# Splitting the second token tile's residual, statistics and normalisation into column halves around the three layer norms, with semaphores recounted

A Trainium2 kernel in raw Bass, reviewed for correctness before it was run.

## The reference

~~~python
import math
import jax, jax.numpy as jnp
from jax import lax
import numpy as np
D_MODEL = 1024
BATCH = 1
SEQ = 256
DEPTH = 2
D_CONV = 256
CONV_WIDTH = 3
D_SSM = 256
SSM_GROUP = 16
N_SSM_GROUPS = D_SSM // SSM_GROUP
SSM_STATE = 64
DT_MIN = 1e-3
DT_MAX = 1e-1
N_Q_HEADS = 8
N_KV_HEADS = 2
HEAD_DIM = 64
D_ATTN = N_Q_HEADS * HEAD_DIM
D_KV = N_KV_HEADS * HEAD_DIM
WINDOW = 128
BLOCK = 128
N_BRANCH = 3
D_FF = 2816
ALPHA = (2 * DEPTH) ** 0.25
BETA = (8 * DEPTH) ** -0.25
LN_EPS = 1e-5
D_IN = 3 * D_CONV + D_SSM + D_ATTN + 2 * D_KV + N_BRANCH * D_MODEL
kernel_name = 'hybrid_gated_conv_s5_swa_macaron_deepnorm'
def layer_norm(x, g, b):
    xf = x.astype(jnp.float32)
    mu = jnp.mean(xf, axis=-1, keepdims=True)
    var = jnp.mean(jnp.square(xf - mu), axis=-1, keepdims=True)
    y = (xf - mu) * lax.rsqrt(var + LN_EPS)
    return (y * g.astype(jnp.float32) + b.astype(jnp.float32)).astype(x.dtype)
def swiglu(x, w_gate, w_up, w_down):
    return (jax.nn.silu(x @ w_gate) * (x @ w_up)) @ w_down
def short_conv_mixer(b_gate, c_gate, h, conv_w, conv_b):
    z = c_gate * h
    kern = conv_w[:, None, :].astype(z.dtype)
    y = lax.conv_general_dilated(z, kern, window_strides=(1,), padding=[(CONV_WIDTH - 1, 0)],
                                 dimension_numbers=('NWC', 'WIO', 'NWC'), feature_group_count=D_CONV)
    return b_gate * (y + conv_b)
def s5_mixer(u, a_re, a_im, log_dt, b_re, b_im, c_re, c_im, d_skip, w_glu):
    f32 = jnp.float32
    bsz, s, _ = u.shape
    uf = u.astype(f32).reshape(bsz, s, N_SSM_GROUPS, SSM_GROUP)
    lr = a_re.astype(f32)
    li = a_im.astype(f32)
    dt = jnp.exp(log_dt.astype(f32))[:, None]
    mag = jnp.exp(lr * dt)
    ang = li * dt
    abar_re = mag * jnp.cos(ang)
    abar_im = mag * jnp.sin(ang)
    nr = abar_re - 1.0
    ni = abar_im
    den = lr * lr + li * li
    coef_re = (nr * lr + ni * li) / den
    coef_im = (ni * lr - nr * li) / den
    br = b_re.astype(f32)
    bi = b_im.astype(f32)
    bbar_re = coef_re[..., None] * br - coef_im[..., None] * bi
    bbar_im = coef_re[..., None] * bi + coef_im[..., None] * br
    bu_re = jnp.einsum('bsgc,gpc->bsgp', uf, bbar_re)
    bu_im = jnp.einsum('bsgc,gpc->bsgp', uf, bbar_im)
    aa_re = jnp.broadcast_to(abar_re, bu_re.shape)
    aa_im = jnp.broadcast_to(abar_im, bu_im.shape)
    def combine(e1, e2):
        a1r, a1i, b1r, b1i = e1
        a2r, a2i, b2r, b2i = e2
        return (a2r * a1r - a2i * a1i,
                a2r * a1i + a2i * a1r,
                a2r * b1r - a2i * b1i + b2r,
                a2r * b1i + a2i * b1r + b2i)
    _, _, xs_re, xs_im = lax.associative_scan(combine, (aa_re, aa_im, bu_re, bu_im), axis=1)
    y = (jnp.einsum('bsgp,gcp->bsgc', xs_re, c_re.astype(f32))
         - jnp.einsum('bsgp,gcp->bsgc', xs_im, c_im.astype(f32)))
    y = y + d_skip.astype(f32).reshape(N_SSM_GROUPS, SSM_GROUP) * uf
    y = jax.nn.gelu(y.reshape(bsz, s, D_SSM))
    y = y * jax.nn.sigmoid(y @ w_glu.astype(f32))
    return y.astype(u.dtype)
def sliding_window_attention(q, k, v, sinks):
    f32 = jnp.float32
    bsz, s, _ = q.shape
    nb = s // BLOCK
    grp = N_Q_HEADS // N_KV_HEADS
    qb = q.astype(f32).reshape(bsz, nb, BLOCK, N_KV_HEADS, grp, HEAD_DIM) * (HEAD_DIM ** -0.5)
    kb = k.astype(f32).reshape(bsz, nb, BLOCK, N_KV_HEADS, HEAD_DIM)
    vb = v.astype(f32).reshape(bsz, nb, BLOCK, N_KV_HEADS, HEAD_DIM)
    pad = ((0, 0), (1, 0), (0, 0), (0, 0), (0, 0))
    kk = jnp.concatenate([jnp.pad(kb, pad)[:, :-1], kb], axis=2)
    vv = jnp.concatenate([jnp.pad(vb, pad)[:, :-1], vb], axis=2)
    scores = jnp.einsum('bnqhgd,bnkhd->bnhgqk', qb, kk)
    qpos = jnp.arange(BLOCK)[:, None] + BLOCK
    kpos = jnp.arange(2 * BLOCK)[None, :]
    diff = qpos - kpos
    band = (diff >= 0) & (diff < WINDOW)
    has_prev = (jnp.arange(nb) > 0)[:, None, None] | (kpos >= BLOCK)[None]
    mask = band[None] & has_prev
    scores = jnp.where(mask[None, :, None, None], scores, -jnp.inf)
    sink = sinks.astype(f32).reshape(N_KV_HEADS, grp)[None, None, :, :, None, None]
    m = jnp.maximum(jnp.max(scores, axis=-1, keepdims=True), sink)
    p = jnp.exp(scores - m)
    probs = p / (jnp.sum(p, axis=-1, keepdims=True) + jnp.exp(sink - m))
    out = jnp.einsum('bnhgqk,bnkhd->bnqhgd', probs, vv)
    return out.reshape(bsz, s, D_ATTN).astype(q.dtype)
def hybrid_mixer(x, w_in, conv_w, conv_b, ssm_a_re, ssm_a_im, ssm_log_dt, ssm_b_re, ssm_b_im,
                 ssm_c_re, ssm_c_im, ssm_d, ssm_w_glu, attn_sinks, w_br_conv, w_br_ssm, w_br_attn, w_out):
    bsz, s, _ = x.shape
    proj = x @ w_in
    widths = [D_CONV, D_CONV, D_CONV, D_SSM, D_ATTN, D_KV, D_KV]
    offs = [int(o) for o in np.cumsum(widths)]
    b_g, c_g, h, u, q, k, v, gates = jnp.split(proj, offs, axis=-1)
    y_conv = short_conv_mixer(b_g, c_g, h, conv_w, conv_b) @ w_br_conv
    y_ssm = s5_mixer(u, ssm_a_re, ssm_a_im, ssm_log_dt, ssm_b_re, ssm_b_im,
                     ssm_c_re, ssm_c_im, ssm_d, ssm_w_glu) @ w_br_ssm
    y_attn = sliding_window_attention(q, k, v, attn_sinks) @ w_br_attn
    g = jax.nn.sigmoid(gates).reshape(bsz, s, N_BRANCH, D_MODEL)
    merged = g[:, :, 0] * y_conv + g[:, :, 1] * y_ssm + g[:, :, 2] * y_attn
    return merged @ w_out
def setup_inputs(seed: int = 0) -> dict:
    key = jax.random.key(seed)
    ks = jax.random.split(key, 32)
    L = DEPTH
    def nrm(k, shape, scale):
        return jax.random.normal(k, shape, jnp.float32) * scale
    def gain(k):
        return 1.0 + nrm(k, (L, D_MODEL), 0.01)
    n_idx = jnp.arange(SSM_STATE, dtype=jnp.float32)
    return {
        'x': nrm(ks[0], (BATCH, SEQ, D_MODEL), 1.0),
        'ffn1_w_gate': nrm(ks[1], (L, D_MODEL, D_FF), D_MODEL ** -0.5),
        'ffn1_w_up': nrm(ks[2], (L, D_MODEL, D_FF), D_MODEL ** -0.5),
        'ffn1_w_down': nrm(ks[3], (L, D_FF, D_MODEL), BETA * D_FF ** -0.5),
        'ln1_g': gain(ks[4]),
        'ln1_b': nrm(ks[5], (L, D_MODEL), 0.01),
        'w_in': nrm(ks[6], (L, D_MODEL, D_IN), D_MODEL ** -0.5),
        'conv_w': nrm(ks[7], (L, CONV_WIDTH, D_CONV), CONV_WIDTH ** -0.5),
        'conv_b': nrm(ks[8], (L, D_CONV), 0.01),
        'ssm_a_re': -0.5 + nrm(ks[9], (L, N_SSM_GROUPS, SSM_STATE), 0.01),
        'ssm_a_im': jnp.pi * n_idx + nrm(ks[10], (L, N_SSM_GROUPS, SSM_STATE), 0.01),
        'ssm_log_dt': jax.random.uniform(ks[11], (L, N_SSM_GROUPS), jnp.float32,
                                         math.log(DT_MIN), math.log(DT_MAX)),
        'ssm_b_re': nrm(ks[12], (L, N_SSM_GROUPS, SSM_STATE, SSM_GROUP), (2 * SSM_GROUP) ** -0.5),
        'ssm_b_im': nrm(ks[13], (L, N_SSM_GROUPS, SSM_STATE, SSM_GROUP), (2 * SSM_GROUP) ** -0.5),
        'ssm_c_re': nrm(ks[14], (L, N_SSM_GROUPS, SSM_GROUP, SSM_STATE), SSM_STATE ** -0.5),
        'ssm_c_im': nrm(ks[15], (L, N_SSM_GROUPS, SSM_GROUP, SSM_STATE), SSM_STATE ** -0.5),
        'ssm_d': nrm(ks[16], (L, D_SSM), 1.0),
        'ssm_w_glu': nrm(ks[17], (L, D_SSM, D_SSM), D_SSM ** -0.5),
        'attn_sinks': nrm(ks[18], (L, N_Q_HEADS), 0.5),
        'w_br_conv': nrm(ks[19], (L, D_CONV, D_MODEL), D_CONV ** -0.5),
        'w_br_ssm': nrm(ks[20], (L, D_SSM, D_MODEL), D_SSM ** -0.5),
        'w_br_attn': nrm(ks[21], (L, D_ATTN, D_MODEL), D_ATTN ** -0.5),
        'w_out': nrm(ks[22], (L, D_MODEL, D_MODEL), BETA * D_MODEL ** -0.5),
        'ln2_g': gain(ks[23]),
        'ln2_b': nrm(ks[24], (L, D_MODEL), 0.01),
        'ffn2_w_gate': nrm(ks[25], (L, D_MODEL, D_FF), D_MODEL ** -0.5),
        'ffn2_w_up': nrm(ks[26], (L, D_MODEL, D_FF), D_MODEL ** -0.5),
        'ffn2_w_down': nrm(ks[27], (L, D_FF, D_MODEL), BETA * D_FF ** -0.5),
        'ln3_g': gain(ks[28]),
        'ln3_b': nrm(ks[29], (L, D_MODEL), 0.01),
    }
def reference(x, ffn1_w_gate, ffn1_w_up, ffn1_w_down, ln1_g, ln1_b, w_in, conv_w, conv_b,
              ssm_a_re, ssm_a_im, ssm_log_dt, ssm_b_re, ssm_b_im, ssm_c_re, ssm_c_im, ssm_d,
              ssm_w_glu, attn_sinks, w_br_conv, w_br_ssm, w_br_attn, w_out, ln2_g, ln2_b,
              ffn2_w_gate, ffn2_w_up, ffn2_w_down, ln3_g, ln3_b):
    for l in range(DEPTH):
        x = layer_norm(ALPHA * x + 0.5 * swiglu(x, ffn1_w_gate[l], ffn1_w_up[l], ffn1_w_down[l]),
                       ln1_g[l], ln1_b[l])
        mix = hybrid_mixer(x, w_in[l], conv_w[l], conv_b[l], ssm_a_re[l], ssm_a_im[l], ssm_log_dt[l],
                           ssm_b_re[l], ssm_b_im[l], ssm_c_re[l], ssm_c_im[l], ssm_d[l], ssm_w_glu[l],
                           attn_sinks[l], w_br_conv[l], w_br_ssm[l], w_br_attn[l], w_out[l])
        x = layer_norm(ALPHA * x + mix, ln2_g[l], ln2_b[l])
        x = layer_norm(ALPHA * x + 0.5 * swiglu(x, ffn2_w_gate[l], ffn2_w_up[l], ffn2_w_down[l]),
                       ln3_g[l], ln3_b[l])
    return x
_drawn_inputs = setup_inputs
def setup_inputs(seed=0):
    import zlib
    import numpy as np
    out = dict(_drawn_inputs(seed))
    spreads = {}
    factors = {'ln1_g': 3.669,
     'ln1_b': 3.439,
     'conv_b': 29.411,
     'ssm_a_re': 64.0,
     'ssm_a_im': 60.688,
     'ssm_log_dt': 62.656,
     'ssm_b_re': 64.0,
     'ssm_b_im': 64.0,
     'ssm_c_re': 64.0,
     'ssm_c_im': 64.0,
     'attn_sinks': 61.76,
     'ln2_g': 3.932,
     'ln2_b': 3.821,
     'ln3_g': 3.776,
     'ln3_b': 3.771}
    for name, (base, spread) in spreads.items():
        noise = np.random.default_rng([zlib.crc32(name.encode()), seed]).standard_normal(out[name].shape)
        drawn = base * np.exp(spread * noise) if base else spread * noise
        out[name] = __import__('jax').numpy.asarray(drawn.astype(out[name].dtype))
    for name, factor in factors.items():
        out[name] = (out[name] * factor).astype(out[name].dtype)
    return out
~~~

## The kernel before

This version passed the check below.

Parts that the change does not touch are left out, as marked.

~~~python
import math
from contextlib import ExitStack
import concourse.bass as bass
from concourse import mybir
F32 = mybir.dt.float32
F32R = mybir.dt.float32r
BF16 = mybir.dt.bfloat16
ALU = mybir.AluOpType
ACT = mybir.ActivationFunctionType
AX = mybir.AxisListType
P = 128
DEPTH, D, SEQ, DFF = 2, 1024, 256, 2816
KC = D // P
NT = SEQ // P
ALPHA = (2 * DEPTH) ** 0.25
EPS = 1e-5
UPPER_FIRST = (4, 5, 6, 7, 0, 1, 2, 3)
SLOTS = 3
CHUNK = 2048
STEPS = DFF // 256
FFN_CHUNKS = 3 * STEPS
PROJ_CHUNKS = 19
MIX_CHUNKS = PROJ_CHUNKS + 8
LAYER_CHUNKS = 2 * FFN_CHUNKS + MIX_CHUNKS
# ... lines 25 to 27 left out
BRANCH = (19, 20, 21, 23)
OUT = (22, 24, 25, 26)
BRANCH_BANKS = ((0, 1, 2), (4, 5, 6), (7, 4, 5), (4, 5, 6))
OFF_B, OFF_C, OFF_H, OFF_U, OFF_Q, OFF_K, OFF_G = 0, 256, 512, 768, 1024, 1536, 1792
HD, HEADS = 64, 8
STATE_TILES = 8
MASKED = -3.0e38
TWO_PI_A = 6.28125
TWO_PI_B = 1.934051513671875e-3
TWO_PI = 2 * math.pi
TWO_PI_C = TWO_PI - TWO_PI_A - TWO_PI_B
ROUND = 1.5 * 2.0 ** 23
DMAS = [1] * LAYER_CHUNKS
for _k in (QA, QB):
    DMAS[MIX0 + _k] = 4
for _k in BRANCH:
    DMAS[MIX0 + _k] = 4
LANDED = [16 * sum(DMAS[_j] for _j in range(_k % SLOTS, _k + 1, SLOTS)) for _k in range(LAYER_CHUNKS)]
LANDED_LAYER = [16 * sum(DMAS[_s::SLOTS]) for _s in range(SLOTS)]
N_LN = 96
ROW_ARE, ROW_AIM, ROW_DT, ROW_CW, ROW_CB, ROW_D, N_SMALL = 0, 16, 32, 48, 60, 64, 68
POOL_LINKS, DVE_LINKS = 76, 56
class Events:
    def __init__(self, sem, layer, before=0, unit=1):
        self.sem, self.layer, self.before, self.unit = sem, layer, before, unit
    def at(self, l, n):
        return l * (self.layer * self.unit) + (n + self.before) * self.unit
class Chain:
    def __init__(self, layer):
        self.layer, self.n, self.base = layer, 0, 0
    def enter(self, l):
        self.before = self.n
        self.base = l * self.layer
    def leave(self):
        assert self.n - self.before == self.layer, (self.n - self.before, self.layer)
    def next(self):
        self.n += 1
        return self.base + self.n
def trunk(nc, x, ffn1_w_gate, ffn1_w_up, ffn1_w_down, ln1_g, ln1_b, w_in, conv_w, conv_b,
          ssm_a_re, ssm_a_im, ssm_log_dt, ssm_b_re, ssm_b_im, ssm_c_re, ssm_c_im, ssm_d,
# ... lines 68 to 70 left out
    with ctx:
        def sb(name, shape, dt=F32):
            return ctx.enter_context(nc.sbuf_tensor(name, shape, dt))
        def overlay(first, second):
            size = [sum(4 * math.prod(shape[1:]) for _, shape, _ in s) for s in (first, second)]
            held, brief = (second, first) if size[1] >= size[0] else (first, second)
            with ExitStack() as own:
                over = [own.enter_context(nc.sbuf_tensor(*a)) for a in brief]
# ... lines 79 to 136 left out
        ps = ctx.enter_context(nc.psum_tensor("ps", [P, 8, 512], F32))
        acc = ps[:, 0:4, :].rearrange("p (t h) n -> p t h n", t=NT)
        def sem(name):
            return ctx.enter_context(nc.semaphore(name))
        x_landed, small_landed, out_stored = sem("x_landed"), sem("small_landed"), sem("out_stored")
        landed = [sem(f"landed{s}") for s in range(SLOTS)]
        layer_landed = Events(sem("layer_landed"), 7, unit=16)
        glu_landed = Events(sem("glu_landed"), 1, unit=16)
        zeros_made = Events(sem("zeros_made"), 1)
        gb_landed = Events(sem("gb_landed"), 6, unit=16)
        consts_made = sem("consts_made")
        rows_made, pro_tp, pro_small = (
            sem("rows_made"), sem("pro_tp"), sem("pro_small"))
        hi_made = Events(sem("hi_made"), LAYER_CHUNKS)
        lo_made = Events(sem("lo_made"), LAYER_CHUNKS, before=SLOTS)
        used = Events(sem("used"), LAYER_CHUNKS, before=SLOTS)
        silu_made = Events(sem("silu_made"), 2 * STEPS)
        h_made = Events(sem("h_made"), 2 * STEPS)
        h_hi = Events(sem("h_hi"), 2 * STEPS)
        h_lo = Events(sem("h_lo"), 2 * STEPS)
        res_made = Events(sem("res_made"), 3 * NT)
        var_made = Events(sem("var_made"), 3 * NT)
        rstd_made = Events(sem("rstd_made"), 3 * NT)
        xn_made = Events(sem("xn_made"), 3 * NT)
        tp_made = Events(sem("tp_made"), 3 * NT, before=NT)
        tp_upper = Events(sem("tp_upper"), 3, before=1)
        xTf_dve = Events(sem("xTf_dve"), 3, before=NT)
        xTf_act = Events(sem("xTf_act"), 3 * NT, before=NT)
        x_hi = Events(sem("x_hi"), 3 * 3, before=3)
        x_lo = Events(sem("x_lo"), 3 * 3, before=3)
        x_made = Events(sem("x_made"), 3 * NT)
        acc_done = Events(sem("acc_done"), 3)
        ax_made = Events(sem("ax_made"), 3 * NT, before=NT)
        in_made = Events(sem("in_made"), 1)
        state_act = Events(sem("state_act"), 4)
        state_dve = Events(sem("state_dve"), 2)
        coef_made = Events(sem("coef_made"), 2)
        cur_made = Events(sem("cur_made"), 1)
        bblk_made = Events(sem("bblk_made"), 1)
        bcT_done = Events(sem("bcT_done"), 1)
        bcT_made = Events(sem("bcT_made"), 1)
        rot_made = Events(sem("rot_made"), 1)
        kT_done = Events(sem("kT_done"), 1)
        kz_made = Events(sem("kz_made"), 1)
        proj_read = Events(sem("proj_read"), PROJ_CHUNKS)
        scores_done = Events(sem("scores_done"), 2)
        s_made = Events(sem("s_made"), 2)
        negm_made = Events(sem("negm_made"), 1)
        exp_made = Events(sem("exp_made"), 1)
        rden_made = Events(sem("rden_made"), 1)
# ... lines 187 to 215 left out
        dve_chain, pool_chain = sem("dve_chain"), sem("pool_chain")
        def cols(slot):
            return slot[:, :].rearrange("p (c n) -> p c n", c=KC)
        def wide(slot):
            return slot[:, :].rearrange("p (c n) -> p c n", c=2)
        block = ctx.enter_context(nc.Block())
        @block.sync
        def _(sp):
            sp.dma_start(res[:, :, :], x[0].rearrange("(t p) d -> p t d", p=P)).then_inc(x_landed, 16)
            sp.sem_inc(lo_made.sem, SLOTS)
            sp.sem_inc(used.sem, SLOTS)
            def load(l, k, parts, slot=None):
                slot = k % SLOTS if slot is None else slot
                sp.wait_ge(lo_made.sem, lo_made.at(l, k - SLOTS + 1))
                sp.sem_inc(carried, 1)
                for dst, src in parts(raw[slot]):
                    sp.dma_start(dst, src).then_inc(landed[slot], 16)
            def at_layer(w, l):
                return w[bass.ds(l, 1)].rearrange("a r n -> (a r) n")
# ... lines 235 to 309 left out
            for t in range(NT):
                sp.wait_ge(x_made.sem, x_made.at(DEPTH - 1, 2 * NT + t + 1))
                sp.dma_start(out[0, t * P:t * P + P, :], res[:, t, :]).then_inc(out_stored, 16)
            sp.wait_ge(out_stored, 16 * NT)
        @block.tensor
        def _(pe):
            mm = nc.tensor.matmul
            def take(l, k):
                pe.wait_ge(lo_made.sem, lo_made.at(l, k + 1))
            def project(slot, bank, l=None, fresh=None):
                h, w = cols(w_hi[slot]), cols(w_lo[slot])
                for m in range(2):
                    o = ps[:, bank, m * SEQ:m * SEQ + SEQ]
                    for i, c in enumerate(UPPER_FIRST):
                        if fresh is not None and m == 0 and c in (4, 0):
                            pe.wait_ge(x_lo.sem, x_lo.at(l, 3 * fresh - (1 if c else 0)))
                        n = slice(m * P, m * P + P)
                        mm(o, h[:, c, n], xT[:, c, 0, :], start=i == 0, stop=False)
                        mm(o, h[:, c, n], xT[:, c, 1, :], start=False, stop=False)
                        last = mm(o, w[:, c, n], xT[:, c, 0, :], start=False, stop=i == KC - 1)
                last.then_inc(used.sem, 1)
            def accumulate(slot, buf, start=False, stop=False, tiles=range(NT)):
                h, w = wide(w_hi[slot]), wide(w_lo[slot])
                for t in tiles:
                    for c in range(2):
                        tok = slice(t * P, t * P + P)
                        for left, right, first in ((rows_hi, h, True), (rows_hi, w, False), (rows_lo, h, False)):
                            for n in range(2):
                                last = mm(acc[:, t, n, :], left[:, buf, c, tok], right[:, c, n * 512:n * 512 + 512],
                                          start=start and first and c == 0, stop=stop and left is rows_lo and c == 1,
                                          skip_group_check=True)
                return last
            def both_done(last):
                last.then_inc(used.sem, 1)
            def transposes(l, norm, t, src):
                b = 6 - 2 * t
                for c in UPPER_FIRST:
                    last = nc.tensor.transpose(ps[:, b + c // 4, (c % 4) * P:(c % 4) * P + P],
                                               src[:, t, c * P:c * P + P], ident[:, :])
                    if t and c == KC - 1:
                        last.then_inc(tp_upper.sem, 1)
                last.then_inc(tp_made.sem, 1)
            def open_acc(l, n):
                pe.wait_ge(res_made.sem, res_made.at(l, n))
                for t in range(NT):
                    for h in range(2):
                        mm(acc[:, t, h, :], zero_b[:, 0:P], zero_b[:, :], start=True, stop=False,
                           skip_group_check=True)
            def ffn(l, f, norm):
                k0, s0 = FFN0[f], f * STEPS
                take(l, k0)
                project(0, 4, l, norm)
                take(l, k0 + 1)
                project(1, 5)
                def step(i):
                    take(l, k0 + i * 3 - 1)
                    pe.wait_ge(silu_made.sem, silu_made.at(l, s0 + i))
                    project(2, 4)
                    take(l, k0 + i * 3)
                    pe.wait_ge(h_made.sem, h_made.at(l, s0 + i))
                    project(0, 5)
                    take(l, k0 + i * 3 + 1)
                    pe.wait_ge(h_lo.sem, h_lo.at(l, s0 + i))
                with pe.Fori(1, STEPS - 1) as i:
                    step(i)
                    accumulate(1, 0).then_inc(used.sem, 1)
                step(STEPS - 1)
                accumulate(1, 0, tiles=(0,))
                take(l, k0 + FFN_CHUNKS - 1)
                pe.wait_ge(h_lo.sem, h_lo.at(l, s0 + STEPS))
                accumulate(2, 1, stop=True, tiles=(0,)).then_inc(acc_done.sem, 1)
                accumulate(1, 0, tiles=(1,)).then_inc(used.sem, 1)
                both_done(accumulate(2, 1, stop=True, tiles=(1,)))
            def norm_transposes(l, norm):
                for t in range(NT):
                    pe.wait_ge(xn_made.sem, xn_made.at(l, norm * NT + t + 1))
                    transposes(l, norm, t, res)
            pe.wait_ge(x_landed, 16)
            pe.wait_ge(consts_made, 1)
            for t in range(NT):
                transposes(0, 0, t, res)
            pe.wait_ge(rows_made, 1)
            pe.wait_ge(small_landed, 16 * 12)
            nc.tensor.transpose(ps[:, 0, 0:N_LN], ln_rows, ident[0:N_LN, 0:N_LN])
            nc.tensor.transpose(ps[:, 0, P:P + N_SMALL], small_rows, ident[0:N_SMALL, 0:N_SMALL]).then_inc(pro_tp, 1)
            pe.wait_ge(pro_small, 1)
            for t in range(NT):
                for h in range(2):
                    mm(acc[:, t, h, :], zero_b[:, 0:P], zero_b[:, :], start=True, stop=False, skip_group_check=True)
            with pe.Fori(0, DEPTH) as l:
                ffn(l, 0, 0)
                norm_transposes(l, 0)
                def chunk(k):
                    take(l, MIX0 + k)
                    if k >= 2:
                        pe.wait_ge(proj_read.sem, proj_read.at(l, k - 1))
                    if k != KV:
                        project((MIX0 + k) % SLOTS, 4 + k % 2)
                def project_kv(slot):
                    h, w = cols(w_hi[slot]), cols(w_lo[slot])
                    for t in range(NT):
                        o = ps[:, 2 + t, 0:SEQ]
                        tok = slice(t * P, t * P + P)
                        for i, c in enumerate(UPPER_FIRST):
                            if t == 0 and i == 0:
                                pe.wait_ge(x_lo.sem, x_lo.at(l, 1))
                            elif t and c in (4, 0):
                                pe.wait_ge(x_lo.sem, x_lo.at(l, 2 if c else 3))
                            mm(o, xT[:, c, 0, tok], h[:, c, :], start=i == 0, stop=False)
                            mm(o, xT[:, c, 0, tok], w[:, c, :], start=False, stop=False)
                            last = mm(o, xT[:, c, 1, tok], h[:, c, :], start=False, stop=i == KC - 1)
                    last.then_inc(used.sem, 1)
                def input_states(q):
                    if q >= 1:
# ... lines 424 to 429 left out
                def output_states(q):
# ... lines 431 to 437 left out
                    last.then_inc(c_done.sem, 1)
                def transpose_probs(S, parts, g0, first):
                    for g in range(parts):
                        if g0 + g >= 2:
# ... lines 442 to 448 left out
                def attend(blk):
                    pe.wait_ge(pT_made.sem, pT_made.at(l, 4 if blk else 6))
                    for m in range(4):
                        terms = [(j, kb) for j in range(2) for kb in range(blk + 1)]
# ... lines 453 to 524 left out
                def branch(j):
# ... lines 526 to 528 left out
                    for b, (y, kc, yc) in enumerate(((y_cs, (0, 1), 0), (y_cs, (2, 3), 0), (y_attn, (4, 5, 6, 7), 4))):
                        if j == 0:
                            y_lo = (yc_lo, ys_lo, ya_lo)[b]
                            pe.wait_ge(y_lo.sem, y_lo.at(l, 2 if b == 2 else 1))
                        elif j == 1 and b < 2:
                            pe.wait_ge(proj_read.sem, proj_read.at(l, PROJ_CHUNKS))
                        elif j == 2 and b:
                            pe.wait_ge(br_read.sem, br_read.at(l, 3 + b))
                        elif j == 3:
                            pe.wait_ge(br_read.sem, br_read.at(l, 8 if b == 0 else 9))
                        for m in range(2):
                            o = ps[:, BRANCH_BANKS[j][b], m * SEQ:m * SEQ + SEQ]
                            n = slice(m * P, m * P + P)
                            for c in kc:
                                mm(o, h[:, c, n], y[:, c - yc, 0, :], start=c == kc[0], stop=False)
                                mm(o, h[:, c, n], y[:, c - yc, 1, :], start=False, stop=False)
                                last = mm(o, w[:, c, n], y[:, c - yc, 0, :], start=False, stop=c == kc[-1])
                    last.then_inc(used.sem, 1)
                def output(j, tiles=range(NT)):
                    k = MIX0 + OUT[j]
                    take(l, k)
                    pe.wait_ge(sum_lo.sem, sum_lo.at(l, j + 1))
                    return accumulate(k % SLOTS, j % 2, start=j == 0, stop=j == 3, tiles=tiles)
                branch(0)
                branch(1)
                branch(2)
                pe.wait_ge(br_read.sem, br_read.at(l, 3))
                output(0).then_inc(used.sem, 1)
                branch(3)
                output(1).then_inc(used.sem, 1)
                output(2, (0,))
                output(3, (0,)).then_inc(acc_done.sem, 1)
                output(2, (1,)).then_inc(used.sem, 1)
                both_done(output(3, (1,)))
                norm_transposes(l, 1)
                open_acc(l, 2 * NT)
                ffn(l, 1, 2)
                norm_transposes(l, 2)
                open_acc(l, 3 * NT)
        @block.scalar
        def _(sc_):
            act_ = nc.scalar.activation
            def split(l, k, slot=None, land=None):
                s = k % SLOTS if slot is None else slot
                n = LANDED[k] if land is None else land
                sc_.wait_ge(landed[s], l * LANDED_LAYER[s] + n)
                sc_.wait_ge(used.sem, used.at(l, k - SLOTS + 1))
                nc.scalar.copy(w_hi[s][:, :], raw[s][:, :]).then_inc(hi_made.sem, 1)
            def silu(l, n, k):
                sc_.wait_ge(used.sem, used.at(l, k + 1))
                act_(act[:, :, :], ps[:, 4, :].rearrange("p (m t) -> p m t", m=2), ACT.Silu).then_inc(silu_made.sem, 1)
            def hidden_hi(l, n, k, buf=0):
                sc_.wait_ge(h_made.sem, h_made.at(l, n))
                sc_.wait_ge(used.sem, used.at(l, k + 1))
                nc.scalar.copy(rows_hi[:, buf], hid[:, :, :]).then_inc(h_hi.sem, 1)
            def discretise(l):
                sc_.wait_ge(in_made.sem, in_made.at(l, 1))
# ... lines 586 to 589 left out
                act_(st_cur[:, 2], sc[:, 2, :], ACT.Sin).then_inc(state_act.sem, 1)
                act_(sc[:, 3, :], sc[:, 2, :], ACT.Sin, scale=0.5).then_inc(state_act.sem, 1)
            def ffn(l, f, ahead):
                k0, s0 = FFN0[f], f * STEPS
# ... lines 594 to 613 left out
            def x_split(ks, t):
                tok = slice(t * P, t * P + P)
                nc.scalar.copy(xT[:, ks, 0, tok], xTf[:, ks, tok]).then_inc(x_hi.sem, 1)
            def norm(l, n0, norm_):
                for t in range(NT):
                    n = norm_ * NT + t + 1
                    if t:
                        sc_.wait_ge(tp_upper.sem, tp_upper.at(l, norm_ + 1))
                    else:
                        sc_.wait_ge(tp_made.sem, tp_made.at(l, n))
# ... lines 624 to 629 left out
                    x_split(slice(4 * t, KC), t)
                sc_.wait_ge(xTf_dve.sem, xTf_dve.at(l, norm_ + 1))
                x_split(slice(0, 4), 1)
            dma = nc.scalar.dma_start
# ... lines 634 to 656 left out
            with sc_.Fori(0, DEPTH) as l:
# ... lines 658 to 663 left out
                def read(k, dst):
                    sc_.wait_ge(used.sem, used.at(l, MIX0 + k + 1))
                    nc.scalar.copy(dst, bank(k).rearrange("p (m t) -> p m t", m=2)).then_inc(proj_read.sem, 1)
                def gate(k):
                    sc_.wait_ge(used.sem, used.at(l, MIX0 + k + 1))
                    g = k - GATE0
                    act_(gates[:, g // 4, 2 * (g % 4):2 * (g % 4) + 2, :], bank(k).rearrange("p (m t) -> p m t", m=2),
# ... lines 671 to 688 left out
                split(l, MIX0 + 2)
                sc_.wait_ge(used.sem, used.at(l, MIX0 + KV + 1))
                kv = ps[:, 2:4, 0:SEQ]
                nc.scalar.copy(k_tok, kv[:, :, 0:P])
# ... lines 693 to 771 left out
                def sum_hi_(j):
                    sc_.wait_ge(sum_made.sem, sum_made.at(l, j + 1))
                    if j >= 2:
                        sc_.wait_ge(used.sem, used.at(l, MIX0 + OUT[j - 2] + 1))
                    nc.scalar.copy(rows_hi[:, j % 2], hid[:, :, :]).then_inc(sum_hi.sem, 1)
                split(l, MIX0 + 22)
                sum_hi_(0)
# ... lines 779 to 791 left out
        def _(pool):
# ... lines 793 to 813 left out
            for t in range(NT):
                nc.gpsimd.tensor_scalar(ax[:, t, :], res[:, t, :], ALPHA, None, ALU.mult).then_inc(ax_made.sem, 1)
            def norm(l, norm_):
                for t in range(NT):
                    pool.wait_ge(var_made.sem, var_made.at(l, norm_ * NT + t + 1))
                    tt(rstd[:, t:t + 1], veps[:, t:t + 1], mhalf[:, :], ALU.pow).then_inc(rstd_made.sem, 1)
                pool.wait_ge(gb_landed.sem, gb_landed.at(l, 2 * norm_ + 2))
                for t in range(NT):
                    pool.wait_ge(tp_made.sem, tp_made.at(l, norm_ * NT + t + 1))
                    tt(res[:, t, :], res[:, t, :], gb[:, 0, :], ALU.mult).then_inc(pool_chain, 1)
                    pool.wait_ge(pool_chain, links.next())
                    tt(res[:, t, :], res[:, t, :], gb[:, 1, :], ALU.add).then_inc(x_made.sem, 1)
                for t in range(NT):
                    pool.wait_ge(x_made.sem, x_made.at(l, norm_ * NT + t + 1))
                    tt(ax[:, t, :], res[:, t, :], alpha[:, :].to_broadcast([P, D]), ALU.mult).then_inc(ax_made.sem, 1)
            with pool.Fori(0, DEPTH) as l:
                links.enter(l)
                pool.wait_ge(cur_made.sem, cur_made.at(l, 1))
                n = 1
                while n < SEQ:
                    k = min(STATE_TILES, 512 // n)
                    for t in range(0, STATE_TILES, k):
# ... lines 836 to 844 left out
                        pool.wait_ge(pool_chain, links.next())
                        tt(rot_c[:, tl, n:2 * n], t0, t1, ALU.subtract).then_inc(pool_chain, 1)
                        pool.wait_ge(pool_chain, links.next())
                        tt(t0, s, cn, ALU.mult).then_inc(pool_chain, 1)
                        pool.wait_ge(pool_chain, links.next())
                        tt(t1, c, sn, ALU.mult).then_inc(pool_chain, 1)
                        pool.wait_ge(pool_chain, links.next())
                        tt(rot_s[:, tl, n:2 * n], t0, t1, ALU.add).then_inc(pool_chain, 1)
                        pool.wait_ge(pool_chain, links.next())
                    n *= 2
                pool.sem_inc(rot_made.sem, 1)
                norm(l, 0)
                def turn_in(q):
# ... lines 858 to 863 left out
                    if q:
                        pool.wait_ge(c_done.sem, c_done.at(l, q))
                    tt(sw[:, 1], tp[:, 0], tp[:, 1], ALU.subtract).then_inc(wim_made.sem, 1)
                def turn_out(q):
                    tl = slice(2 * q, 2 * q + 2)
# ... lines 869 to 872 left out
                    pool.wait_ge(pool_chain, links.next())
                    tt(sw[:, 1], tp[:, 0], tp[:, 1], ALU.add).then_inc(xim_made.sem, 1)
                def normalise(S, blk, n):
                    tt(S[:, :, :], S[:, :, :], rden[:, blk, :].rearrange("p (h o) -> p h o", o=1)
                       .to_broadcast([P, HEADS, n]), ALU.mult).then_inc(probs_made.sem, 1)
# ... lines 878 to 893 left out
        def _(dve):
# ... lines 895 to 897 left out
            def f32(t):
                return t.bitcast(F32)
            def rest(l, k, slot=None):
                s = k % SLOTS if slot is None else slot
                dve.wait_ge(hi_made.sem, hi_made.at(l, k + 1))
                tt(w_lo[s][:, :], raw[s][:, :], f32(w_hi[s][:, :]), ALU.subtract).then_inc(lo_made.sem, 1)
            def hidden(l, n, k, waits=True):
                dve.wait_ge(used.sem, used.at(l, k + 1))
                if waits:
                    dve.wait_ge(h_lo.sem, h_lo.at(l, n - 1))
                dve.wait_ge(silu_made.sem, silu_made.at(l, n))
                tt(hid[:, :, :], act[:, :, :], ps[:, 5, :].rearrange("p (m t) -> p m t", m=2), ALU.mult
                   ).then_inc(h_made.sem, 1)
            def hidden_lo(l, n, buf=0):
                dve.wait_ge(h_hi.sem, h_hi.at(l, n))
                tt(rows_lo[:, buf], hid[:, :, :], f32(rows_hi[:, buf]), ALU.subtract).then_inc(h_lo.sem, 1)
            def ffn(l, f, ahead, early=None, late=None):
                k0, s0 = FFN0[f], f * STEPS
# ... lines 916 to 924 left out
                    rest(l, k0 + i * 3 + 2, 2)
                    hidden(l, s0 + 1 + i, k0 + i * 3)
                    if not last:
                        rest(l, k0 + i * 3 + 3, 0)
                step(1, False)
                if early:
                    early()
                with dve.Fori(2, STEPS - 1) as i:
                    step(i, False)
                if late:
                    late()
                step(STEPS - 1, True)
                hidden_lo(l, s0 + STEPS, 1)
            def x_rest(l, n, ks, t):
                dve.wait_ge(x_hi.sem, x_hi.at(l, n))
                tok = slice(t * P, t * P + P)
                tt(xT[:, ks, 1, tok], xTf[:, ks, tok], f32(xT[:, ks, 0, tok]), ALU.subtract).then_inc(x_lo.sem, 1)
            def norm(l, norm_, k, scale):
                def normalised(t):
                    if t:
                        dve.wait_ge(used.sem, used.at(l, k + 1))
                    else:
                        dve.wait_ge(acc_done.sem, acc_done.at(l, norm_ + 1))
                    dve.wait_ge(ax_made.sem, ax_made.at(l, norm_ * NT + t + 1 - NT))
                    stt(res[:, t, :], ps[:, 2 * t:2 * t + 2, :].rearrange("p b n -> p (b n)"), scale, ax[:, t, :],
                        ALU.mult, ALU.add).then_inc(res_made.sem, 1)
                    dve.wait_ge(res_made.sem, res_made.at(l, norm_ * NT + t + 1))
                    for h in range(2):
                        last = nc.vector.bn_stats(bnst[:, t, h, :], res[:, t, h * 512:h * 512 + 512])
                    last.then_inc(dve_chain, 1)
                    dve.wait_ge(dve_chain, links.next())
                    dve.sem_inc(carried, 1)
                    nc.vector.bn_aggr(mv[:, t, :], bnst[:, t, :, :]).then_inc(dve_chain, 1)
                    dve.wait_ge(dve_chain, links.next())
                    ts(veps[:, t:t + 1], mv[:, t, 1:2], EPS, None, ALU.add).then_inc(var_made.sem, 1)
                    dve.wait_ge(rstd_made.sem, rstd_made.at(l, norm_ * NT + t + 1))
                    ts(res[:, t, :], res[:, t, :], mv[:, t, 0:1], rstd[:, t:t + 1], ALU.subtract, ALU.mult
                       ).then_inc(xn_made.sem, 1)
                normalised(0)
                normalised(1)
                x_rest(l, norm_ * 3 + 1, slice(0, KC), 0)
                dve.wait_ge(tp_made.sem, tp_made.at(l, norm_ * NT + 2))
                for c in range(4):
                    last = ts(xTf[:, c, P:2 * P], ps[:, 4, c * P:c * P + P],
                              ln_cur[:, 2 * norm_, c:c + 1], ln_cur[:, 2 * norm_ + 1, c:c + 1], ALU.mult, ALU.add)
                last.then_inc(xTf_dve.sem, 1)
                x_rest(l, norm_ * 3 + 2, slice(4, KC), 1)
                x_rest(l, norm_ * 3 + 3, slice(0, 4), 1)
            for t in range(NT):
                dve.wait_ge(tp_made.sem, tp_made.at(0, t + 1 - NT))
                copy(xTf[:, 0:4, t * P:t * P + P], ps[:, 6 - 2 * t, :].rearrange("p (c n) -> p c n", c=4)
                     ).then_inc(xTf_dve.sem, 1)
                x_rest(0, t - 2, slice(4 * t, KC), t)
            x_rest(0, 0, slice(0, 4), 1)
            dve.wait_ge(small_landed, 16 * 12)
            for g in range(2):
                last = copy(small_rows[ROW_DT:ROW_DT + 16, g * HD:g * HD + HD], dt_rows[:, g:g + 1].to_broadcast([16, HD]))
            last.then_inc(rows_made, 1)
# ... lines 983 to 986 left out
            with dve.Fori(0, DEPTH) as l:
# ... lines 988 to 997 left out
                def discretise():
# ... lines 999 to 1006 left out
                    dve.wait_ge(dve_chain, after(tt(sc[:, 4, :], li, sc[:, 0, :], ALU.mult)))
                    dve.wait_ge(dve_chain, after(ts(sc[:, 5, :], sc[:, 4, :], 1.0 / TWO_PI, ROUND, ALU.mult, ALU.add)))
                    dve.wait_ge(dve_chain, after(ts(sc[:, 5, :], sc[:, 5, :], ROUND, None, ALU.subtract)))
                    for part in (TWO_PI_A, TWO_PI_B, TWO_PI_C):
                        dve.wait_ge(dve_chain, after(
                            stt(sc[:, 4, :], sc[:, 5, :], -part, sc[:, 4, :], ALU.mult, ALU.add)))
                    ts(sc[:, 2, :], sc[:, 4, :], 3.1415925, -3.1415925, ALU.min, ALU.max).then_inc(state_dve.sem, 1)
                    tt(sc[:, 5, :], lr, lr, ALU.mult)
                    dve.wait_ge(dve_chain, after(tt(sc[:, 6, :], li, li, ALU.mult)))
                    dve.wait_ge(dve_chain, after(tt(sc[:, 5, :], sc[:, 5, :], sc[:, 6, :], ALU.add)))
                    dve.wait_ge(dve_chain, after(nc.vector.reciprocal(sc[:, 4, :], sc[:, 5, :])))
                    dve.wait_ge(state_act.sem, state_act.at(l, 4))
                    dve.wait_ge(dve_chain, after(tt(sc[:, 5, :], sc[:, 3, :], sc[:, 3, :], ALU.mult)))
                    dve.wait_ge(dve_chain, after(ts(cos, sc[:, 5, :], -2.0, 1.0, ALU.mult, ALU.add)))
                    copy(rot_c[:, :, 0], cos)
                    copy(rot_s[:, :, 0], sin).then_inc(cur_made.sem, 1)
                    tt(sc[:, 6, :], mag, sin, ALU.mult)
                    dve.wait_ge(dve_chain, after(tt(sc[:, 5, :], mag, cos, ALU.mult)))
                    dve.wait_ge(dve_chain, after(ts(sc[:, 5, :], sc[:, 5, :], 1.0, None, ALU.subtract)))
                    for o, a, b, op in ((coef_r, 5, 6, ALU.add), (coef_i, 6, 5, ALU.subtract)):
                        tt(sc[:, 0, :], sc[:, a, :], lr, ALU.mult)
# ... lines 1028 to 1032 left out
                def input_matrices():
                    nc.vector.memset(b_blk[:, :, :, :], 0.0)
                    nc.vector.memset(bTz[:, :, :, :], 0.0).then_inc(zeros_made.sem, 1)
                    dve.wait_ge(coef_made.sem, coef_made.at(l, 2))
                    dve.wait_ge(layer_landed.sem, layer_landed.at(l, 7))
# ... lines 1038 to 1055 left out
                def turn_in(q):
# ... lines 1057 to 1063 left out
                    if q:
                        dve.wait_ge(c_done.sem, c_done.at(l, q))
                    tt(sw[:, 0], td[:, 0], td[:, 1], ALU.add).then_inc(dve_chain, 1)
                    dve.wait_ge(dve_chain, links.next())
                def scan(q):
# ... lines 1069 to 1075 left out
                def turn_out(q):
# ... lines 1077 to 1080 left out
                    dve.wait_ge(dve_chain, links.next())
                    tt(sw[:, 0], td[:, 0], td[:, 1], ALU.subtract).then_inc(xre_made.sem, 1)
                def scaled_scores(S, n, bank, keys):
                    dve.wait_ge(scores_done.sem, scores_done.at(l, n))
                    k = keys.stop - keys.start
                    band = mask[:, keys].rearrange("p (o k) -> p o k", o=1).to_broadcast([P, HEADS, k])
                    src = ps[:, bank:bank + HEADS * k // 512, :].rearrange("p b (h k) -> p (b h) k", k=k)
                    stt(S[:, :, :], src, HD ** -0.5, band, ALU.mult, ALU.add).then_inc(s_made.sem, 1)
                def attn_rest(n, blk):
                    dve.wait_ge(ya_hi.sem, ya_hi.at(l, n))
                    tok = slice(blk * P, blk * P + P)
                    tt(y_attn[:, :, 1, tok], ps[:, 3, :].rearrange("p (m q) -> p m q", m=4),
                       f32(y_attn[:, :, 0, tok]), ALU.subtract).then_inc(ya_lo.sem, 1)
                def branch_sum(j):
                    dve.wait_ge(used.sem, used.at(l, MIX0 + BRANCH[j] + 1))
                    if j:
                        dve.wait_ge(sum_lo.sem, sum_lo.at(l, j))
# ... lines 1098 to 1101 left out
                    dve.wait_ge(br_read.sem, br_read.at(l, 3 * j + 2))
                    tt(hid[:, :, :], hid[:, :, :], act[:, :, :], ALU.add).then_inc(dve_chain, 1)
                    dve.wait_ge(dve_chain, links.next())
                    tt(act[:, :, :], g[:, 2], y[2], ALU.mult).then_inc(br_read.sem, 1)
                    dve.wait_ge(br_read.sem, br_read.at(l, 3 * j + 3))
                    tt(hid[:, :, :], hid[:, :, :], act[:, :, :], ALU.add).then_inc(sum_made.sem, 1)
                def sum_rest(j):
                    dve.wait_ge(sum_hi.sem, sum_hi.at(l, j + 1))
                    tt(rows_lo[:, j % 2], hid[:, :, :], f32(rows_hi[:, j % 2]), ALU.subtract).then_inc(sum_lo.sem, 1)
                def lo(k):
                    rest(l, MIX0 + k)
# ... lines 1113 to 1118 left out
                lo(6)
                nc.vector.tensor_reduce(mx[:, 0, :], S0[:, :, :], AX.X, ALU.max).then_inc(dve_chain, 1)
                dve.wait_ge(dve_chain, links.next())
                both = sinks[:, :].rearrange("p (o h) -> p o h", o=1).to_broadcast([P, 2, HEADS])
                tt(mx[:, :, :], mx[:, :, :], both, ALU.max).then_inc(dve_chain, 1)
                dve.wait_ge(dve_chain, links.next())
                ts(negm[:, :, :], mx[:, :, :], -1.0, None, ALU.mult).then_inc(dve_chain, 1)
                dve.wait_ge(dve_chain, links.next())
                tt(esink[:, :, :], both, negm[:, :, :], ALU.add).then_inc(negm_made.sem, 1)
                lo(7)
                lo(8)
# ... lines 1130 to 1201 left out
_INPUTS = ["x", "ffn1_w_gate", "ffn1_w_up", "ffn1_w_down", "ln1_g", "ln1_b", "w_in", "conv_w", "conv_b",
# ... lines 1203 to 1205 left out
def kernel(**inputs):
# ... lines 1207 to 1211 left out
    for name in _INPUTS:
        a = np.ascontiguousarray(inputs[name])
        arrays[f"in_{name}"] = a
        args.append(nc.dram_tensor(f"in_{name}", a.shape, mybir.dt.from_np(a.dtype), kind="ExternalInput").ap())
    args.append(nc.dram_tensor("out", (1, SEQ, D), F32, kind="ExternalOutput").ap())
# ... lines 1217 to 1219 left out
~~~

## The change

The change shortens the serial tail at each layer norm. For the second token tile, TensorE finishes the left 512 output columns (bank 2) before the right 512 (bank 3) and signals between them, so VectorE forms the left residual and its statistics while TensorE is still accumulating the right half. The normalised tile is then written upper half first, and the transposes of its upper chunks start before the lower half is ready. `acc_done`, `xn_made` and `DVE_LINKS` are recounted to match.

~~~diff
--- before.py
+++ after.py
@@ -45,9 +45,9 @@
 LANDED = [16 * sum(DMAS[_j] for _j in range(_k % SLOTS, _k + 1, SLOTS)) for _k in range(LAYER_CHUNKS)]
 LANDED_LAYER = [16 * sum(DMAS[_s::SLOTS]) for _s in range(SLOTS)]
 N_LN = 96
 ROW_ARE, ROW_AIM, ROW_DT, ROW_CW, ROW_CB, ROW_D, N_SMALL = 0, 16, 32, 48, 60, 64, 68
-POOL_LINKS, DVE_LINKS = 76, 56
+POOL_LINKS, DVE_LINKS = 76, 59
 class Events:
     def __init__(self, sem, layer, before=0, unit=1):
         self.sem, self.layer, self.before, self.unit = sem, layer, before, unit
     def at(self, l, n):
@@ -156,17 +156,17 @@
         h_lo = Events(sem("h_lo"), 2 * STEPS)
         res_made = Events(sem("res_made"), 3 * NT)
         var_made = Events(sem("var_made"), 3 * NT)
         rstd_made = Events(sem("rstd_made"), 3 * NT)
-        xn_made = Events(sem("xn_made"), 3 * NT)
+        xn_made = Events(sem("xn_made"), 3 * 3)
         tp_made = Events(sem("tp_made"), 3 * NT, before=NT)
         tp_upper = Events(sem("tp_upper"), 3, before=1)
         xTf_dve = Events(sem("xTf_dve"), 3, before=NT)
         xTf_act = Events(sem("xTf_act"), 3 * NT, before=NT)
         x_hi = Events(sem("x_hi"), 3 * 3, before=3)
         x_lo = Events(sem("x_lo"), 3 * 3, before=3)
         x_made = Events(sem("x_made"), 3 * NT)
-        acc_done = Events(sem("acc_done"), 3)
+        acc_done = Events(sem("acc_done"), 3 * 2)
         ax_made = Events(sem("ax_made"), 3 * NT, before=NT)
         in_made = Events(sem("in_made"), 1)
         state_act = Events(sem("state_act"), 4)
         state_dve = Events(sem("state_dve"), 2)
@@ -327,24 +327,29 @@
                         mm(o, h[:, c, n], xT[:, c, 0, :], start=i == 0, stop=False)
                         mm(o, h[:, c, n], xT[:, c, 1, :], start=False, stop=False)
                         last = mm(o, w[:, c, n], xT[:, c, 0, :], start=False, stop=i == KC - 1)
                 last.then_inc(used.sem, 1)
-            def accumulate(slot, buf, start=False, stop=False, tiles=range(NT)):
+            def accumulate(slot, buf, start=False, stop=False, tiles=range(NT), halves=((0, 1),)):
                 h, w = wide(w_hi[slot]), wide(w_lo[slot])
                 for t in tiles:
-                    for c in range(2):
-                        tok = slice(t * P, t * P + P)
-                        for left, right, first in ((rows_hi, h, True), (rows_hi, w, False), (rows_lo, h, False)):
-                            for n in range(2):
-                                last = mm(acc[:, t, n, :], left[:, buf, c, tok], right[:, c, n * 512:n * 512 + 512],
-                                          start=start and first and c == 0, stop=stop and left is rows_lo and c == 1,
-                                          skip_group_check=True)
+                    for half in halves:
+                        for c in range(2):
+                            tok = slice(t * P, t * P + P)
+                            for left, right, first in ((rows_hi, h, True), (rows_hi, w, False), (rows_lo, h, False)):
+                                for n in half:
+                                    last = mm(acc[:, t, n, :], left[:, buf, c, tok], right[:, c, n * 512:n * 512 + 512],
+                                              start=start and first and c == 0,
+                                              stop=stop and left is rows_lo and c == 1, skip_group_check=True)
+                        if half == (0,):
+                            last.then_inc(acc_done.sem, 1)
                 return last
-            def both_done(last):
-                last.then_inc(used.sem, 1)
-            def transposes(l, norm, t, src):
+            def transposes(l, norm, t, src, fresh=True):
                 b = 6 - 2 * t
                 for c in UPPER_FIRST:
+                    if fresh and c == 4:
+                        pe.wait_ge(xn_made.sem, xn_made.at(l, norm * 3 + t + 1))
+                    elif fresh and t and c == 0:
+                        pe.wait_ge(xn_made.sem, xn_made.at(l, norm * 3 + 3))
                     last = nc.tensor.transpose(ps[:, b + c // 4, (c % 4) * P:(c % 4) * P + P],
                                                src[:, t, c * P:c * P + P], ident[:, :])
                     if t and c == KC - 1:
                         last.then_inc(tp_upper.sem, 1)
@@ -378,17 +383,16 @@
                 take(l, k0 + FFN_CHUNKS - 1)
                 pe.wait_ge(h_lo.sem, h_lo.at(l, s0 + STEPS))
                 accumulate(2, 1, stop=True, tiles=(0,)).then_inc(acc_done.sem, 1)
                 accumulate(1, 0, tiles=(1,)).then_inc(used.sem, 1)
-                both_done(accumulate(2, 1, stop=True, tiles=(1,)))
+                accumulate(2, 1, stop=True, tiles=(1,), halves=((0,), (1,))).then_inc(used.sem, 1)
             def norm_transposes(l, norm):
                 for t in range(NT):
-                    pe.wait_ge(xn_made.sem, xn_made.at(l, norm * NT + t + 1))
                     transposes(l, norm, t, res)
             pe.wait_ge(x_landed, 16)
             pe.wait_ge(consts_made, 1)
             for t in range(NT):
-                transposes(0, 0, t, res)
+                transposes(0, 0, t, res, fresh=False)
             pe.wait_ge(rows_made, 1)
             pe.wait_ge(small_landed, 16 * 12)
             nc.tensor.transpose(ps[:, 0, 0:N_LN], ln_rows, ident[0:N_LN, 0:N_LN])
             nc.tensor.transpose(ps[:, 0, P:P + N_SMALL], small_rows, ident[0:N_SMALL, 0:N_SMALL]).then_inc(pro_tp, 1)
@@ -543,13 +547,13 @@
                                 mm(o, h[:, c, n], y[:, c - yc, 0, :], start=c == kc[0], stop=False)
                                 mm(o, h[:, c, n], y[:, c - yc, 1, :], start=False, stop=False)
                                 last = mm(o, w[:, c, n], y[:, c - yc, 0, :], start=False, stop=c == kc[-1])
                     last.then_inc(used.sem, 1)
-                def output(j, tiles=range(NT)):
+                def output(j, tiles=range(NT), halves=((0, 1),)):
                     k = MIX0 + OUT[j]
                     take(l, k)
                     pe.wait_ge(sum_lo.sem, sum_lo.at(l, j + 1))
-                    return accumulate(k % SLOTS, j % 2, start=j == 0, stop=j == 3, tiles=tiles)
+                    return accumulate(k % SLOTS, j % 2, start=j == 0, stop=j == 3, tiles=tiles, halves=halves)
                 branch(0)
                 branch(1)
                 branch(2)
                 pe.wait_ge(br_read.sem, br_read.at(l, 3))
@@ -558,9 +562,9 @@
                 output(1).then_inc(used.sem, 1)
                 output(2, (0,))
                 output(3, (0,)).then_inc(acc_done.sem, 1)
                 output(2, (1,)).then_inc(used.sem, 1)
-                both_done(output(3, (1,)))
+                output(3, (1,), ((0,), (1,))).then_inc(used.sem, 1)
                 norm_transposes(l, 1)
                 open_acc(l, 2 * NT)
                 ffn(l, 1, 2)
                 norm_transposes(l, 2)
@@ -939,30 +943,43 @@
                 dve.wait_ge(x_hi.sem, x_hi.at(l, n))
                 tok = slice(t * P, t * P + P)
                 tt(xT[:, ks, 1, tok], xTf[:, ks, tok], f32(xT[:, ks, 0, tok]), ALU.subtract).then_inc(x_lo.sem, 1)
             def norm(l, norm_, k, scale):
-                def normalised(t):
-                    if t:
-                        dve.wait_ge(used.sem, used.at(l, k + 1))
-                    else:
-                        dve.wait_ge(acc_done.sem, acc_done.at(l, norm_ + 1))
+                def residual(t, ns):
                     dve.wait_ge(ax_made.sem, ax_made.at(l, norm_ * NT + t + 1 - NT))
-                    stt(res[:, t, :], ps[:, 2 * t:2 * t + 2, :].rearrange("p b n -> p (b n)"), scale, ax[:, t, :],
-                        ALU.mult, ALU.add).then_inc(res_made.sem, 1)
-                    dve.wait_ge(res_made.sem, res_made.at(l, norm_ * NT + t + 1))
-                    for h in range(2):
-                        last = nc.vector.bn_stats(bnst[:, t, h, :], res[:, t, h * 512:h * 512 + 512])
-                    last.then_inc(dve_chain, 1)
+                    at = slice(512 * ns.start, 512 * ns.stop)
+                    return stt(res[:, t, at], ps[:, 2 * t + ns.start:2 * t + ns.stop, :].rearrange("p b n -> p (b n)"),
+                               scale, ax[:, t, at], ALU.mult, ALU.add)
+                def stats(t, h):
+                    return nc.vector.bn_stats(bnst[:, t, h, :], res[:, t, h * 512:h * 512 + 512])
+                def deviation(t):
                     dve.wait_ge(dve_chain, links.next())
                     dve.sem_inc(carried, 1)
                     nc.vector.bn_aggr(mv[:, t, :], bnst[:, t, :, :]).then_inc(dve_chain, 1)
                     dve.wait_ge(dve_chain, links.next())
                     ts(veps[:, t:t + 1], mv[:, t, 1:2], EPS, None, ALU.add).then_inc(var_made.sem, 1)
                     dve.wait_ge(rstd_made.sem, rstd_made.at(l, norm_ * NT + t + 1))
-                    ts(res[:, t, :], res[:, t, :], mv[:, t, 0:1], rstd[:, t:t + 1], ALU.subtract, ALU.mult
+                def normalise(t, at):
+                    ts(res[:, t, at], res[:, t, at], mv[:, t, 0:1], rstd[:, t:t + 1], ALU.subtract, ALU.mult
                        ).then_inc(xn_made.sem, 1)
-                normalised(0)
-                normalised(1)
+                dve.wait_ge(acc_done.sem, acc_done.at(l, 2 * norm_ + 1))
+                residual(0, slice(0, 2)).then_inc(res_made.sem, 1)
+                dve.wait_ge(res_made.sem, res_made.at(l, norm_ * NT + 1))
+                stats(0, 0)
+                stats(0, 1).then_inc(dve_chain, 1)
+                deviation(0)
+                normalise(0, slice(0, D))
+                dve.wait_ge(acc_done.sem, acc_done.at(l, 2 * norm_ + 2))
+                residual(1, slice(0, 1)).then_inc(dve_chain, 1)
+                dve.wait_ge(dve_chain, links.next())
+                stats(1, 0)
+                dve.wait_ge(used.sem, used.at(l, k + 1))
+                residual(1, slice(1, 2)).then_inc(res_made.sem, 1)
+                dve.wait_ge(res_made.sem, res_made.at(l, norm_ * NT + 2))
+                stats(1, 1).then_inc(dve_chain, 1)
+                deviation(1)
+                normalise(1, slice(D // 2, D))
+                normalise(1, slice(0, D // 2))
                 x_rest(l, norm_ * 3 + 1, slice(0, KC), 0)
                 dve.wait_ge(tp_made.sem, tp_made.at(l, norm_ * NT + 2))
                 for c in range(4):
                     last = ts(xTf[:, c, P:2 * P], ps[:, 4, c * P:c * P + P],
~~~

## The check

The check is the build for the chip, then a run in the instruction-level simulator with its race detector on. The run must end, and the outputs must be finite and agree with the reference within bounds. The ways it can end:

A. it passes
B. a data race: two accesses to the same memory (SBUF, PSUM or DRAM) that nothing orders, a PSUM bank conflict among them
C. a semaphore race: a wait that different increments can meet, or an increment or clear that is not ordered with a wait and can change what the wait sees
D. deadlock or hang: instructions wait on each other for ever, whether the build finds the cycle, the simulator stops, or the run times out
E. NaN or inf turns up in an output or on the way
F. wrong values: finite, but they differ from the reference by more than the check allows
G. a read of memory that was never written or still holds another tile's data, or an access out of bounds
H. the build refuses the kernel: no space, an operand or instruction that the hardware rules do not allow, or a check of the builder such as low-precision accumulation
I. the chip stops the program with an error

## The review, before the run

**PSUM banks 2 and 3 (most exposed).** `acc` maps tile 1, half 0 to bank 2 and half 1 to bank 3. With `halves=((0,), (1,))`, TensorE issues six matmuls into bank 2. The last of them (`rows_lo`, `c == 1`) has `stop` and increments `acc_done`; six matmuls into bank 3 follow. VectorE's `residual(1, slice(0, 1))` reads `ps[:, 2:3, :]`, so the overlapping accesses are in different banks. The PSUM page of the Trainium skill makes the bank and quadrant the unit of collision, so this is legal. `residual(1, slice(1, 2))` still waits for `used.at(l, k + 1)`, attached to the final bank 3 matmul. Earlier chunks into bank 2 precede the signal in TensorE order.

**Bank reuse.** `open_acc` waits for `res_made`, whose second increment per norm is on the right-half residual, after the left one has completed. Before the mixer reuses banks 0 to 3, TensorE has waited for the third `xn_made` in `transposes`, which follows both residuals.

**`acc_done`.** Each norm gets one increment from tile 0 and one from the `half == (0,)` branch. The default `(0, 1)` does not match that branch, so other calls add nothing. That is 6 per layer against `3 * 2`, with waits at `2 * norm_ + 1` and `+ 2`. TensorE is the only source.

**`xn_made`.** There is one increment for tile 0 and two for tile 1, so 9 per layer against `3 * 3`. `UPPER_FIRST` starts at 4, so tile 0 waits for +1. Tile 1 waits for +2 at `c == 4` and +3 at `c == 0`. `normalise` writes upper, then lower, which matches. The prologue passes `fresh=False`.

**`dve_chain`.** Per norm the increments are `stats(0, 1)`, the aggregate, the left residual, `stats(1, 1)` and the aggregate. That is 5 where there were 4. Three norms add 3, so 56 becomes 59 and the assertion in `leave` holds. Each increment is waited for before the next is issued.

**VectorE read after write.** The left residual reaches `stats(1, 0)` through `dve_chain`, and the right residual reaches `stats(1, 1)` through `res_made`. `stats(1, 0)` has no increment of its own. It precedes `stats(1, 1)` on the same engine, whose increment `deviation` awaits; the old pair of `bn_stats` relied on the same order. `mv` and `rstd` are awaited before both normalise calls.

**Earlier write of `res[:, 1, 0:512]`.** It no longer waits for `used`. The previous readers of `res` itself on other engines are Pool and the transposes. `ax_made` covers Pool, and in its `norm` Pool itself waited for `tp_made`, so both are closed there; before norm 0 of the first layer the transposes are covered by `acc_done`, whose increment is on a later matmul of TensorE.

**Transposes against normalise.** TensorE reads columns 512 to 1023 while VectorE writes 0 to 511, which is disjoint. `tp_upper` now comes before the lower half is normalised, but ScalarE reads only bank 5 from it. Pool rewrites `res[:, 1, :]` only after the full `tp_made`.

**Deadlock.** Neither new wait closes a cycle. TensorE finishes both halves without needing VectorE's norm, and VectorE's two normalise calls do not wait for TensorE.

**Shapes and numerics.** A one-bank slice rearranges to `[P, 512]`, matching `ax[:, t, at]`. Each output element sees the same order of additions, and `bn_stats` covers the same halves as before. There are no new uninitialised reads.

**Least trust.** `stats(1, 1)` is now a `bn_stats` with a wait directly before it and an increment on it. Previously one `bn_stats` followed the wait and the other had the increment. `bn_aggr` has both but is separated from its wait by `dve.sem_inc(carried, 1)`, for a reason the visible code does not give. Other VectorE operations have both without that step, so a build refusal is possible but unlikely. Omitted lines could also hold another use of `acc_done` or `xn_made` with the old numbering; none is visible.

Chances: A 86%, B 4%, C 1%, D 2%, E 1%, F 2%, G 1%, H 3%, I 0%.

Forecast: A

## The result

The version passed the check.

## Which parts matter

Each of these was run through the same check:

- the change without its part at lines 943 to 964 (from `def normalised(t):`) of the kernel before: was refused by the build ("AssertionError: (56, 59) /   line 1221, in kernel: trunk(nc, *args) /   line 897, in trunk: @block.vector")

## Why

The passing run covers the whole change. The reasons below are read from the code, except where the run with a part left out is named.

**Banks 2 and 3.** TensorE writes `acc[:, 1, 0, :]` (bank 2), then `acc[:, 1, 1, :]` (bank 3), because `for half in halves` lies outside the loops over `c` and operands. The signal `if half == (0,): last.then_inc(acc_done.sem, 1)` is attached to the last bank 2 matmul. VectorE waits for `acc_done.at(l, 2 * norm_ + 2)` and reads only `ps[:, 2:3, :]`. It reads bank 3 after `used.at(l, k + 1)`, whose increment is on the last bank 3 matmul.

With the old nesting, `n` is innermost and bank 2 is not finished until just before the end. A signal placed early there would let VectorE read a bank still being written (not run).

**Count of `acc_done`.** Tile 0 gives one increment and the left half of tile 1 gives one, so each norm has 2 and each layer 6, matching `3 * 2`. The default `halves=((0, 1),)` yields the tuple `(0, 1)`, which never equals `(0,)`, so the other calls of `accumulate` add nothing.

Had the `halves` argument been left off the FFN's last call, norm 0 of the first layer would post only 1. TensorE would go on to the tile 1 transposes and wait for the second `xn_made`. In VectorE's code that increment comes after its wait for the second `acc_done`, so both would wait for ever (not run).

**Transposes against normalise.** `UPPER_FIRST` begins at 4. Tile 1 therefore waits for `norm * 3 + 2` before columns 512 to 1023 and for `norm * 3 + 3` before columns 0 to 511. VectorE posts these in the same order: `normalise(1, slice(D // 2, D))`, then `normalise(1, slice(0, D // 2))`. Swapping the two calls, or dropping the `c == 0` wait, would let TensorE read columns that VectorE is still writing (not run).

`tp_upper` now fires while the lower half may be unfinished. It stands after chunk 7 and releases only bank 5, whereas the later chunks go to bank 4. Pool's rewrite of `res[:, 1, :]` waits for the full `tp_made`.

**`res_made`.** Of tile 1's two residuals only the right one increments it; with tile 0's increment each norm still posts 2, as `3 * NT` requires. `open_acc` waits for that second increment. VectorE reaches it only after the left residual has completed through `dve_chain`.

**`dve_chain`.** Each norm had 4 links and now has 5; the extra one orders the left residual before `stats(1, 0)`. Three norms raise 56 to 59. The run without the part at lines 943 to 964 was refused with `AssertionError: (56, 59)`. This confirms that the old body makes 56 links against the new constant. The full version built, so its count is 59. A stale 56 would also have been refused by `leave` (not run).

**What is not settled.** That refusal came at build time, so it says nothing of the runtime waits. By reading, the same version would also post only two `xn_made` per norm where TensorE waits for three. No single wait was removed in any run, and no timing is shown, so neither the necessity of each wait nor the gain in speed is demonstrated.

## On a chip

The simulator pass leaves open how the overlap of TensorE writing bank 3 with VectorE reading bank 2 behaves on a chip; no chip run is shown. The PSUM page of the Trainium skill reports different banks running clean in its measurements, and the VectorE page warns that the engine's drain does not make a read directly after a write safe; the code puts a semaphore between the left residual and `stats(1, 0)`.

## The review in hindsight

The forecast was right. The deciding step was counting each semaphore over a norm and a layer: 2 and 6 for `acc_done`, 3 and 9 for `xn_made`, 5 links for `dve_chain`. The `xn_made` waits were also matched to the order in which the halves are written. The claim "Three norms add 3, so 56 becomes 59" agrees with the refusal `(56, 59)` when the old body meets the new constant.

The review also took up the less obvious point that the left residual overwrites `res[:, 1, 0:512]` without waiting for `used`, by naming earlier readers of `res` itself and what orders them.

Its place of least trust, a `bn_stats` carrying both a wait and an increment, was no obstacle: the build accepted it. That was stated as unlikely and given little weight, so it is not a real flaw.

## What to carry to other kernels

When one signal is split into two for halves of a tile, check that the producer's loop nest really finishes the first half before the second, and that the halves lie in different PSUM banks or quadrants if another engine reads one early. Recount every semaphore per trip, including the calls that use the default argument and must add nothing. Match the consumer's chunk order to the producer's order of halves. An assertion in the kernel's own code on the number of links, as in `leave`, catches a changed number of `links.next()` calls; it does not count the increments themselves, and the refusal shown tests no other semaphore.
